# A change to a kernel

A Trainium2 kernel in raw Bass. Each change is traced through the code before it is run; then its result is given, and at the end why.

## The inputs

From the reference program:

~~~python
D_MODEL = 2048
BATCH = 1
SEQ = 256
DEPTH = 2
CHUNK = 64
Q_BLOCK = 128
EPS = 1e-6
M_HEADS = 4
M_DQK = 128
M_DV = 256
F_HEADS = 8
F_DH = 128
G_HEADS = 4
G_DK = 256
G_DV = 512
G_RANK = 16
G_TAU = 16.0
D_FF = 5632
CONV_W = 3
N_EVEN = (DEPTH + 1) // 2
N_ODD = DEPTH // 2
EVEN_SIZES = (M_HEADS * M_DQK, M_HEADS * M_DQK, M_HEADS * M_DV, M_HEADS * M_DV, 2 * M_HEADS,
              F_HEADS * F_DH, F_HEADS * F_DH, F_HEADS * F_DH, F_HEADS)
EVEN_IN = sum(EVEN_SIZES)
EVEN_OUT = M_HEADS * M_DV + F_HEADS * F_DH
ODD_SIZES = (G_HEADS * G_DK, G_HEADS * G_DK, G_HEADS * G_DV, G_HEADS * G_DV, G_RANK)
ODD_IN = sum(ODD_SIZES)
ODD_OUT = G_HEADS * G_DV
kernel_name = "hybrid_mlstm_fox_gla_convffn_block"
_drawn_inputs = setup_inputs
def setup_inputs(seed: int = 0) -> dict:
    key = jax.random.key(seed)
    ks = jax.random.split(key, 24)
    nrm = jax.random.normal
    d = D_MODEL
    x = nrm(ks[0], (BATCH, SEQ, d), jnp.float32)
    c = nrm(ks[1], (BATCH, d), jnp.float32)
    ada_w = nrm(ks[2], (DEPTH, d, 6 * d), jnp.float32) * (0.5 * d ** -0.5)
    ada_b = 0.02 * nrm(ks[3], (DEPTH, 6 * d), jnp.float32)
    norm_w = 1.0 + 0.05 * nrm(ks[4], (DEPTH, 4, d), jnp.float32)
    even_in_w = nrm(ks[5], (N_EVEN, d, EVEN_IN), jnp.float32) * d ** -0.5
    i_b = 0.1 * nrm(ks[6], (N_EVEN, M_HEADS), jnp.float32)
    f_b = jnp.linspace(3.0, 6.0, M_HEADS)[None, :] + 0.1 * nrm(ks[7], (N_EVEN, M_HEADS), jnp.float32)
    m_gate_b = jnp.concatenate([i_b, f_b], axis=-1)
    m_norm_w = 1.0 + 0.05 * nrm(ks[8], (N_EVEN, M_HEADS * M_DV), jnp.float32)
    fox_f_b = jnp.linspace(1.0, 4.0, F_HEADS)[None, :] + 0.1 * nrm(ks[9], (N_EVEN, F_HEADS), jnp.float32)
    even_out_w = nrm(ks[10], (N_EVEN, EVEN_OUT, d), jnp.float32) * EVEN_OUT ** -0.5
    odd_in_w = nrm(ks[11], (N_ODD, d, ODD_IN), jnp.float32) * d ** -0.5
    gla_a_w2 = nrm(ks[12], (N_ODD, G_RANK, G_HEADS * G_DK), jnp.float32) * G_RANK ** -0.5
    gla_a_b = 0.1 * nrm(ks[13], (N_ODD, G_HEADS * G_DK), jnp.float32)
    gla_norm_w = 1.0 + 0.05 * nrm(ks[14], (N_ODD, G_HEADS * G_DV), jnp.float32)
    odd_out_w = nrm(ks[15], (N_ODD, ODD_OUT, d), jnp.float32) * ODD_OUT ** -0.5
    ffn_in_w = nrm(ks[16], (DEPTH, d, 2 * D_FF), jnp.float32) * d ** -0.5
    ffn_conv_w = nrm(ks[17], (DEPTH, CONV_W, 1, 2 * D_FF), jnp.float32) * CONV_W ** -0.5
    ffn_conv_b = 0.02 * nrm(ks[18], (DEPTH, 2 * D_FF), jnp.float32)
    ffn_out_w = nrm(ks[19], (DEPTH, D_FF, d), jnp.float32) * D_FF ** -0.5
    return {"x": x, "c": c, "ada_w": ada_w, "ada_b": ada_b, "norm_w": norm_w,
            "even_in_w": even_in_w, "m_gate_b": m_gate_b, "m_norm_w": m_norm_w,
            "fox_f_b": fox_f_b, "even_out_w": even_out_w, "odd_in_w": odd_in_w,
            "gla_a_w2": gla_a_w2, "gla_a_b": gla_a_b, "gla_norm_w": gla_norm_w,
            "odd_out_w": odd_out_w, "ffn_in_w": ffn_in_w, "ffn_conv_w": ffn_conv_w,
            "ffn_conv_b": ffn_conv_b, "ffn_out_w": ffn_out_w}
def setup_inputs(seed=0):
    import zlib
    import numpy as np
    out = dict(_drawn_inputs(seed))
    spreads = {}
    factors = {'m_norm_w': 4.709, 'gla_a_b': 3.974, 'gla_norm_w': 3.87, 'ffn_conv_b': 3.638}
    for name, (base, spread) in spreads.items():
        noise = np.random.default_rng([zlib.crc32(name.encode()), seed]).standard_normal(out[name].shape)
        drawn = base * np.exp(spread * noise) if base else spread * noise
        out[name] = jnp.asarray(drawn.astype(out[name].dtype))
    for name, factor in factors.items():
        out[name] = (out[name] * factor).astype(out[name].dtype)
    return out
~~~

## The kernel

This version passes the check below. Parts that the changes do not touch are left out, as marked.

~~~python
from contextlib import ExitStack
import numpy as np
import concourse.bass as bass
from concourse import mybir
F32 = mybir.dt.float32
F32R = mybir.dt.float32r
U8 = mybir.dt.uint8
ALU = mybir.AluOpType
ACT = mybir.ActivationFunctionType
AX_X = mybir.AxisListType.X
P = 128
T = 256
TB = T // P
D = 2048
DK = D // P
EPS = 1e-6
LAYERS = 2
M_HEADS, M_DQK, M_DV = 4, 128, 256
F_HEADS, F_DH = 8, 128
G_HEADS, G_DK, G_DV, G_RANK, G_TAU = 4, 256, 512, 16, 16.0
# ... lines 21 to 26 stand in the diff
PIECES = D // P * (D // PIECE)
SECTIONS = 6 * LAYERS
# ... lines 29 to 33 left out
class Phase:
    def __init__(self, kind, layer, bodies, units, ada, group=0, dest=0, side=None, side0=0, ring=(0, 1)):
        self.kind, self.layer, self.bodies, self.units, self.ada = kind, layer, bodies, units, ada
        self.group, self.dest, self.side, self.side0 = group, dest, side, side0
        self.per_body = sum(ada)
        self.k_units = len(range(0, FF_GROUPS[group], 4)) if kind == "ff_down" else 4
# ... lines 40 to 46 stand in the diff
        self.n0, self.t0, self.a0, self.pairs = n, t, a, pairs
        self.end = n + self.bodies * self.units
        self.a_end = a + self.bodies * self.per_body
        self.closes = self.per_body > 0 and self.a_end % PIECES == 0
        pairs += 2 * self.bodies if self.kind == "ff_up" else 0
        return self.end, t + self.bodies * self.tiles, self.a_end, pairs
    def token_unit(self, j):
        if self.kind == "mixed" and j < 8:
            return j % 2, tail(self)[0][j // 2], j < 2, j >= 6
        tile, g = divmod(j, self.k_units)
        return tile, g, g == 0, g == self.k_units - 1
    def straight(self, i):
        first = self.a0 + i * self.per_body
        return (i < self.head or i >= self.bodies - self.peel
                or any(a % PIECES in (0, PIECES - 1) for a in range(first, first + self.per_body)))
PAIR, EARLY, ROWS, GAMMA, STORED, HEADS, ADA_SLOTS = (0, 1), (0, 1, 2, 3), 6, 4, (3, 7), (8, 9), 10
MQ, MK, MO, FQ, FK = 0, 4, 8, 16, 24
# ... lines 64 to 70 stand in the diff
              Phase("columns", 0, 2, 4, (2,) * 4, dest=MO, side="mlstm"),
              Phase("mixed", 0, 1, 16, (0, 0, 1, 1, 1, 2, 2, 2, 1, 1, 2, 2, 2, 1, 1, 1), ring=(0, 1, ROWS)),
              Phase("ff_up", 0, 8, 4, (1, 1, 1, 0), 0, ring=(0, 1, GAMMA)),
              Phase("ff_down", 0, 1, 16, down, 0, ring=(0, 1, GAMMA, GAMMA + 1)),
              Phase("ff_up", 0, 8, 4, (1, 1, 1, 0), 1, ring=(0, 1, GAMMA)),
# ... lines 76 to 82 stand in the diff
              Phase("mixed", 1, 1, 16, (0, 0, 0, 1, 2, 2, 2, 2, 0, 1, 2, 2, 2, 1, 1, 0), ring=HEADS + (0, 1)),
              Phase("ff_up", 1, 8, 4, no, 0), Phase("ff_down", 1, 1, 16, (1,) * 16, 0),
              Phase("ff_up", 1, 8, 4, no, 1), Phase("ff_down", 1, 1, 16, (1,) * 16, 1),
              Phase("ff_up", 1, 6, 4, no, 2), Phase("ff_down", 1, 1, 12, no * 3, 2)]
    state = (0, 0, 2 * PIECES, 0)
    for ph in phases:
        state = ph.place(*state)
        starts_gla = ph.side == "gla" and ph.side0 == 0
        ph.head = int(starts_gla or ph.sums or ph.norms or ph.kind in ("ff_up", "ff_down"))
# ... lines 92 to 107 left out
SCALAR_SCALES, VECTOR_SCALES = (0, 1, 2, 3, 4, 6), (5, 7)
S_R, S_RHO, S_EPS, S_WARM = 64, 66, 68, 69
# ... lines 110 to 117 left out
    for n, ph in enumerate(PHASES):
# ... lines 119 to 140 left out
V_AB = V_GNORM + G_HEADS * G_DV // P
V_GATEB = V_AB + G_HEADS * G_DK // P
# ... lines 143 to 145 left out
V_END = V_CONV + LAYERS * FF_TILES * (CONV_W + 1)
V_AT = 32 * T
REGION = V_AT + TB * D
# ... lines 149 to 155 left out
    def __init__(self, sem, start=0):
        self.sem, self.base, self.at, self.extra = sem, start, start, 0
# ... lines 158 to 176 left out
        ph.now = at
# ... lines 178 to 186 left out
def mlstm_steps(i, j):
    if j == 0:
        return [(i - 1, 1, 3)][:i] + [(i, 0, 0)]
# ... lines 190 to 196 stand in the diff
            return ctx.enter_context(nc.sbuf_tensor(name, shape, dt))
        def sem(name):
            return ctx.enter_context(nc.semaphore(name))
        def flat(ap):
            return ap.rearrange("p a t -> p (a t)")
# ... lines 202 to 204 left out
        region = sb("region", [P, REGION])
# ... lines 206 to 215 left out
        vec = sb("vec", [P, V_END])
# ... lines 217 to 219 left out
        ident = sb("ident", [P, P])
        ones = sb("ones", [P, T])
        causal = sb("causal", [P, TB, T])
        blocks = sb("blocks", [P, LEVELS + 1, P], U8)
        gates = sb("gates", [GATES, T])
# ... lines 225 to 228 left out
        values = split2(region[:, V_AT:REGION])
# ... lines 230 to 235 left out
        dot_junk = region[:, V_AT + 5 * T:V_AT + 7 * T]
        gamma_rows = region[0:DK, V_AT + 7 * T:V_AT + 7 * T + P]
        gamma_row = region[:, V_AT + 8 * T:V_AT + 16 * T]
# ... lines 239 to 244 stand in the diff
        def row(k, size=T, rows=GATES):
            return extra[0:rows, (1 + k) * T:(1 + k) * T + size]
# ... lines 247 to 279 left out
        def key_decays(b, tb):
# ... lines 281 to 285 left out
            first, n = half[:, :, 0:1, 0:1], P // (2 * b)
            at_ = first.offset + P // 2 - 1
# ... lines 288 to 293 stand in the diff
        s_lo = sem("lo_ready")
        s_unit = sem("unit_done")
        s_evac = sem("tile_evacuated")
        s_piece = [sem(f"piece_ready{j}") for j in range(ADA_SLOTS)]
        s_head = [sem(f"head_piece_ready{j}") for j in range(HEAD_SLOTS)]
        s_mac = sem("piece_summed")
        s_pair = sem("section_halves_added")
# ... lines 301 to 306 stand in the diff
        s_root = sem("root_ready")
        s_xt = sem("head_transposed")
# ... lines 309 to 313 left out
        s_hact = sem("head_act_ready")
# ... lines 315 to 325 left out
        s_na = sem("normed_by_scalar")
        s_nv = sem("normed_by_vector")
# ... lines 328 to 362 left out
        def _(sp):
            sp.dma_start(cond[:, :], c_dram.broadcast_to([P, D])).then_inc(s_in["c"], 16)
            sp.dma_start(x[:, :, :], x_dram).then_inc(s_in["x"], 16)
            sp.dma_start(ident[:, :], ident_dram).then_inc(s_in["ident"], 16)
            def load_unit(n, slot):
                src = w_dram[bass.ds(n, 1)].rearrange("a p n -> p (a n)")
                sp.dma_start(raw[:, slot, :], src).then_inc(s_raw[slot], 16)
            def load_piece(a, slot):
                src = ada_dram[bass.ds(a, 1)].rearrange("a p n -> p (a n)")
                sp.dma_start(pieces[slot], src).then_inc(s_piece[slot], 16)
            for kt in range(DK):
                for k in range(4):
                    at, slot = 4 * kt + k, (4 * kt + k) % HEAD_SLOTS
                    if at >= HEAD_SLOTS:
                        sp.wait_ge(s_mac, at - HEAD_SLOTS + 1)
                    src = ada_dram[PIECES * (1 - k // 2) + 2 * kt + k % 2]
# ... lines 379 to 384 stand in the diff
            for slot in EARLY[0:2]:
                load_piece(FIRST + slot, slot)
            sp.dma_start(causal[:, :, :], causal_dram).then_inc(s_in["causal"], 16)
            sp.dma_start(extra[:, :], blocks_dram).then_inc(s_in["blocks"], 16)
            for n in range(RAW_SLOTS):
# ... lines 390 to 395 stand in the diff
            load_unit(RAW_SLOTS, 0)
            def open_slots(number, ph, j):
                if number == 5 and j == 0:
                    sp.wait_ge(s["mlstm_scores_ready"], M_HEADS)
                    load_piece(OPENED[5, ROWS], ROWS)
                if number == 6 and j == 0:
                    sp.wait_ge(s_yg, CHUNKS + 1)
# ... lines 403 to 408 stand in the diff
                if number == 13 and j == 0:
                    sp.wait_ge(s_yg, 2 * (CHUNKS + 1))
                    load_piece(OPENED[13, GAMMA], GAMMA)
                if number == 15 and j == 7:
                    sp.wait_ge(s["gla_level_product"], 2 * (LEVELS + 1))
                    for slot in HEADS:
                        load_piece(OPENED[16, slot], slot)
                if number == 16 and j == 2:
                    sp.wait_ge(s["gla_attended"], G_HEADS)
                    for slot in PAIR:
                        load_piece(OPENED[16, slot], slot)
            for number, ph in enumerate(PHASES):
                def body(i, ph=ph, number=number):
                    ahead = piece_ahead(ph, ph.now)
                    k = 0
                    for j in range(ph.units):
                        n = unit(ph, i, j)
                        if not isinstance(n, int) or n + RAW_SLOTS + 1 < UNITS:
                            sp.wait_ge(s_lo, RAW_SLOTS + n + 2)
# ... lines 428 to 430 left out
                        for _ in range(ph.ada[j]):
                            a = ph.a0 + i * ph.per_body + k
                            if ahead[k] > 0:
                                sp.wait_ge(s_mac, a + 1)
                                load_piece(a + ahead[k], ph.ring[k % len(ph.ring)])
                            k += 1
                if ph.kind == "gates" and ph.layer == 1:
                    sp.wait_ge(s["mlstm_stored"], 2 + M_HEADS)
                    sp.wait_ge(s_mac, last_use(ROWS, PAUSE) + 1)
                    sp.dma_start(g_w2, w2_dram).then_inc(s["loaded_a_w2"], 16)
# ... lines 441 to 446 left out
            for k, (tb, at, size) in enumerate(X_PIECES):
                sp.wait_ge(s_x, UPDATES * (2 * LAYERS - 1) + k + 1)
                sp.dma_start(out_dram[:, tb, at:at + size], x[:, tb, at:at + size]).then_inc(s_store, 16)
            sp.wait_ge(s_store, 16 * len(X_PIECES))
        @block.scalar
        def _(sc):
# ... lines 453 to 463 left out
            def root(at_, scale=1.0, bias=0.0):
                sc.wait_ge(s_mean, means.step())
                sc.activation(at_, at_, ACT.Sqrt, bias=bias, scale=scale).then_inc(s_root, 1)
            def token_root(at, size):
                root(stat[:, at:at + size], 1.0 / D, stat[:, S_EPS:S_EPS + 1])
            def x_root(tb, size=1):
                sc.wait_ge(s_mean, means.step())
                sc.activation(stat[:, S_RHO + tb:S_RHO + tb + size], stat[:, S_SQUARES + tb:S_SQUARES + tb + size], ACT.Sqrt,
                              bias=stat[:, S_EPS:S_EPS + 1], scale=1.0 / D).then_inc(s_root, 1)
# ... lines 473 to 481 left out
            def pre_norm(ph):
                q = 2 * ph.layer + int(ph.kind == "ff_up")
                sh = 6 * ph.layer + 3 * int(ph.kind == "ff_up")
                def scaled(p):
# ... lines 486 to 488 left out
                    for kt in (2 * p, 2 * p + 1):
                        i_ = sc.activation(y[:, kt, :], bank[4 + p % 4][:, (kt % 2) * T:(kt % 2 + 1) * T], ACT.Identity,
                                           bias=mod[:, sh, kt:kt + 1], scale=alpha[:, kt:kt + 1])
                    i_.then_inc(s_na, 1)
                def high(p):
                    if p in VECTOR_SCALES:
                        sc.wait_ge(s_nv, len(VECTOR_SCALES) * (q - 1) + VECTOR_SCALES.index(p) + 1)
                    else:
                        sc.wait_ge(s_na, len(SCALAR_SCALES) * (q - 1) + SCALAR_SCALES.index(p) + 1)
# ... lines 498 to 505 left out
            def square_y(ph, chunk):
                m = 2 * ph.layer + int(ph.kind == "ff_down")
                for tb in range(TB):
                    if tb == 0:
                        sc.wait_ge(s_yt, CHUNKS * m + chunk + 1)
                    else:
                        sc.wait_ge(s_evac, 2 + ph.t0 + chunk + 1)
# ... lines 513 to 528 left out
            def gamma_row_dmas(ph, j):
                m = 2 * ph.layer + int(ph.kind == "ff_down")
                if j == 3:
                    sc.wait_ge(s_rows, m + 1)
                    sc.dma_start(row_dram.rearrange("a (k p) -> (a k) p", p=P), gamma_rows).then_inc(s_row_out, 16)
                if j == 5:
                    if ph.kind == "mixed":
                        sc.wait_ge(*((s["mlstm_stored"], 2 + M_HEADS) if ph.layer == 0 else (s["gla_stored"], G_HEADS)))
                    else:
                        sc.wait_ge(s_mac, ph.a0)
# ... lines 539 to 545 stand in the diff
                sc.wait_ge(s["gate_abs_exp"], 2)
                sc.activation(gate_t1, gate_t1, ACT.Ln, bias=1.0).then_inc(s["gate_log_ready"], 1)
# ... lines 548 to 590 left out
            def after_split(ph, i, j):
                if ph.side == "fox":
                    pair, r = fox_pair(ph, i, j)
                    for k in range(2):
                        done = 2 * pair + k + 1
                        if r == 1:
                            sc.wait_ge(s["fox_max_ready"], done)
                            for tb in range(TB):
                                l_ = fox_l(k)[:, tb, 0:seen(tb)]
                                i_ = sc.activation(l_, l_, ACT.Exp,
                                                   bias=column(4 * k + tb), accum_out=column(4 * k + 2 + tb))
# ... lines 602 to 609 left out
                if ph.side == "mlstm":
                    for of, k, step in mlstm_steps(i, j):
                        done = 2 * of + k + 1
                        if step == 0:
                            sc.wait_ge(s["fox_stored"], 2 + F_HEADS)
                            sc.wait_ge(s["mlstm_stored"], done)
                            sc.activation(m_q(k), u_tile(MQ + 2 * of + k), ACT.Copy,
                                          scale=float(M_DQK) ** -0.5).then_inc(s["mlstm_queries_staged"], 1)
                        if step == 1:
                            sc.wait_ge(s["mlstm_max_ready"], done)
                            for tb in range(TB):
                                sc.activation(column(8 * k + 4 + tb),
                                              stat[:, bass.ds(32 + tb * GATES + M_HEADS + 2 * of + k, 1)], ACT.Exp,
                                              bias=column(8 * k + tb), scale=-1.0)
# ... lines 624 to 636 left out
                if ph.side == "decay":
                    if j == 1:
# ... lines 639 to 641 left out
                        for dh in range(2):
                            z_ps, bias = bank[4][:, dh * T:(dh + 1) * T], vec[:, bass.ds(V_AB + 2 * i + dh, 1)]
                            sc.activation(region[:, bass.ds((GR + 8 + 2 * i + dh) * T, T)], z_ps, ACT.Identity,
                                          bias=bias)
# ... lines 646 to 844 left out
        def _(ve):
# ... lines 846 to 891 left out
            def x_update(chunk, tb):
                at = slice(chunk * 512, (chunk + 1) * 512)
                ve.scalar_tensor_tensor(out=x[:, tb, at], in0=yt[:, tb, at], scalar=stat[:, S_R + tb:S_R + tb + 1],
                                        in1=x[:, tb, at], op0=ALU.mult, op1=ALU.add).then_inc(s_x, 1)
            def pre_norm(ph):
                q = 2 * ph.layer + int(ph.kind == "ff_up")
                sh = 6 * ph.layer + 3 * int(ph.kind == "ff_up")
                def scaled(p):
# ... lines 900 to 903 left out
                    i_.then_inc(s_nv, 1)
# ... lines 905 to 929 left out
            def gamma_to_rows(ph):
                m = 2 * ph.layer + int(ph.kind == "ff_down")
                ve.wait_ge(s_gt, m + 1)
                ve.tensor_copy(gamma_rows, bank[4][0:DK, 0:P]).then_inc(s_rows, 1)
# ... lines 934 to 949 left out
            def sum_of_new_squares(m):
                ve.wait_ge(s_gsq, UPDATES * (m + 1))
                ve.tensor_reduce(stat[:, S_TOTAL:S_TOTAL + 4], split2(stat[:, S_DOT:S_DOT + 4 * CHUNKS], 4), AX_X,
                                 ALU.add).then_inc(s_v, own.tick())
# ... lines 954 to 965 left out
            def post_norm(ph, between):
# ... lines 967 to 971 left out
                ve.tensor_reduce(r, split2(stat[:, S_Y:S_Y + TB * CHUNKS]), AX_X, ALU.add).then_inc(s_mean, 1)
# ... lines 973 to 981 left out
                if last:
                    for k, (tb, at, size) in enumerate(X_PIECES):
                        x_at = x[:, tb, at:at + size]
                        ve.scalar_tensor_tensor(out=x_at, in0=yt[:, tb, at:at + size], scalar=r[:, tb:tb + 1], in1=x_at,
                                                op0=ALU.mult, op1=ALU.add).then_inc(s_x, 1)
# ... lines 987 to 999 left out
            def mid_low(ph, q, slot):
                ve.wait_ge(s_mh, ph.pairs + q + 1)
# ... lines 1002 to 1007 stand in the diff
                                        op1=ALU.subtract).then_inc(s_v, own.tick())
# ... lines 1009 to 1013 left out
                ve.tensor_copy(gate_rows[0:M_HEADS, :], gates[0:M_HEADS, :]).then_inc(s["gate_rows_ready"], 1)
# ... lines 1015 to 1017 left out
            def before_split(ph, i, j):
                if ph.side == "fox":
                    pair, r = fox_pair(ph, i, j)
                    if r == 0:
                        for k in range(2):
                            row_of(k, M_HEADS + 2 * pair + k).then_inc(s["fox_row_ready"], 1)
# ... lines 1024 to 1107 left out
            def after_split(ph, i, j):
                if ph.side == "fox":
                    pair, r = fox_pair(ph, i, j)
                    for k in range(2):
                        done = 2 * pair + k + 1
                        if r == 1:
                            ve.wait_ge(s_in["causal"], 16)
# ... lines 1115 to 1182 left out
            def mlstm_normed(i, k):
# ... lines 1184 to 1190 left out
                i_.then_inc(s["mlstm_stored"], 1)
# ... lines 1192 to 1229 left out
            def gate_work(ph, j):
                if ph.layer == 0:
# ... lines 1232 to 1236 left out
                    if j == 2:
                        mlstm_normed(1, 1)
                        ve.wait_ge(s["mlstm_stored"], 2 + M_HEADS)
# ... lines 1240 to 1266 left out
            ve.sem_inc(s_evac, 2)
# ... lines 1268 to 1270 left out
            ve.sem_inc(s["mlstm_stored"], 2)
# ... lines 1272 to 1283 left out
            def head_low(kt):
                ve.wait_ge(s_hhi, kt + 1)
                ve.tensor_tensor(act[:, kt, T:2 * T], y[:, kt, :], act[:, kt, 0:T].bitcast(F32),
# ... lines 1287 to 1292 stand in the diff
                    x_diag(0, tb)
                ve.wait_ge(s_cond, 1)
                for kt in range(DK):
# ... lines 1296 to 1301 left out
                    if kt == 0:
                        ve.wait_ge(s_in["vec"], 16)
# ... lines 1304 to 1312 left out
                for b in range(1, 8, 2):
                    if b < 7:
                        ve.wait_ge(s_hbank, b + 1)
                    else:
                        ve.wait_ge(s_slab, DK)
# ... lines 1318 to 1323 stand in the diff
                    split_next(ph, 0, 0)
                if ph.side == "fox" and ph.side0 == 0:
# ... lines 1326 to 1332 left out
                def body(i, ph=ph):
# ... lines 1334 to 1344 left out
                    for j in range(ph.units):
                        before_split(ph, i, j)
                        if not (ph.norms and first_body(i) and j == 0):
                            split_next(ph, i, j)
# ... lines 1349 to 1354 stand in the diff
                        if ph.kind == "ff_down" and first_body(i) and j == 0:
                            ff_product(last_up, 2 * last_up.bodies - 1, 1)
# ... lines 1357 to 1375 left out
                        tile_ps = bank[2 * (tile_no % 2)][:, 0:T]
# ... lines 1377 to 1379 left out
                        if ph.tokens and complete:
                            at_ = bass.ds(ph.dest + (i * ph.tiles + tile) * 512, 512)
                            for tb in range(TB):
# ... lines 1383 to 1385 left out
                                elif ph.kind == "ff_down" and ph.group > 0:
                                    i_ = ve.tensor_tensor(yt[:, tb, at_], yt[:, tb, at_], tok_ps, ALU.add)
                                else:
                                    i_ = ve.tensor_copy(yt[:, tb, at_], tok_ps)
# ... lines 1390 to 1398 stand in the diff
                        elif ph.kind == "columns":
                            ve.tensor_reduce(region[:, bass.ds((ph.dest + ph.units * i + j) * T, T)], tile_parts, AX_X,
                                             ALU.add).then_inc(s_evac, 1)
                        elif ph.kind == "ff_up":
# ... lines 1403 to 1409 left out
                            ve.wait_ge(s_evac, 2 + ph.t0 + i * ph.tiles + tile)
                            if ph.layer == 0:
                                ve.wait_ge(s_half, 2 * ph.pairs + 4 * i + j + 1)
                                ve.tensor_tensor(ff_sum, tile_ps, ff_half, ALU.add).then_inc(s_v, own.tick())
                            else:
                                ve.tensor_reduce(ff_sum, tile_parts, AX_X, ALU.add).then_inc(s_v, own.tick())
                            mine()
                            ve.tensor_scalar(out_, tile_sum, vec[:, bass.ds(ch + 2, 1)], vec[:, bass.ds(ch + 3, 1)],
                                             ALU.mult, ALU.add).then_inc(s_v, own.tick())
                            mine()
                            ve.scalar_tensor_tensor(out=out_[:, 1:T], in0=tile_sum[:, 0:T - 1],
                                                    scalar=vec[:, bass.ds(ch + 1, 1)], in1=out_[:, 1:T],
                                                    op0=ALU.mult, op1=ALU.add).then_inc(s_v, own.tick())
                            mine()
                            ve.scalar_tensor_tensor(out=out_[:, 2:T], in0=tile_sum[:, 0:T - 2],
                                                    scalar=vec[:, bass.ds(ch, 1)], in1=out_[:, 2:T],
                                                    op0=ALU.mult, op1=ALU.add).then_inc(s_evac, 1)
                        after_evac(ph, i, j)
# ... lines 1428 to 1436 stand in the diff
                if ph.kind in ("mixed", "columns") and ph.side in (None, "mlstm"):
# ... lines 1438 to 1459 left out
        def _(pe):
# ... lines 1461 to 1463 left out
            def head():
# ... lines 1465 to 1473 left out
                for kt in range(DK):
                    pe.wait_ge(s_raw[kt % RAW_SLOTS], 16 * (kt // RAW_SLOTS + 1))
                    pe.wait_ge(s_hn, kt + 1)
                    for c in range(DK):
                        i_ = pe.matmul(bank[c // 2][:, (c % 2) * T:(c % 2 + 1) * T],
                                       raw[:, kt % RAW_SLOTS, c * P:(c + 1) * P], y[:, kt, :],
                                       start=kt == 0 and c % 2 == 0, stop=kt == DK - 1 and c % 2 == 1)
                        if kt == DK - 1 and c % 2 == 1 and c < DK - 1:
                            i_.then_inc(s_hbank, 1)
# ... lines 1483 to 1488 stand in the diff
                        pe.wait_ge(s_yg, (CHUNKS + 1) * q + k - 1)
                    elif k == 2:
# ... lines 1491 to 1495 left out
            def x_transposes(q, p):
                pe.wait_ge(s_x, UPDATES * (q - 1) + TB * (p // 2 + 1))
                if p >= 4:
                    pe.wait_ge(s_na, len(SCALAR_SCALES) * (q - 1) + p - 3)
# ... lines 1500 to 1542 left out
            def mlstm_work(ph, i, j):
                for of, k, step in mlstm_steps(i, j):
                    done = 2 * of + k + 1
                    if step == 0:
                        pe.wait_ge(s["mlstm_stored"], done)
# ... lines 1548 to 1569 left out
            def product(h, lv):
# ... lines 1571 to 1577 left out
                for tb in range(TB if lv == 0 else 1):
                    for dh in range(2):
                        queries = by_block(g_q, tb) if lv == 0 else by_block(g_k, 1)
                        i_ = pe.matmul(dst[:, tb * P:(tb + 1) * P], by_block(g_k, tb)[:, dh, :], queries[:, dh, :],
# ... lines 1582 to 1590 stand in the diff
                        i_ = pe.matmul(bank[4][:, dh * T:(dh + 1) * T],
                                       g_w2[:, bass.ds((2 * i + dh) * P, P)], gates[:, :], start=True, stop=True)
# ... lines 1593 to 1627 left out
            pe.wait_ge(s_in["ident"], 16)
            head()
            for ph in PHASES:
# ... lines 1631 to 1636 stand in the diff
                    pe.wait_ge(s_diag, TB * (q + 1))
                    for p in range(4):
                        x_transposes(q, p)
                if ph.side == "fox" and ph.side0 == 0:
                    pe.wait_ge(s["gate_rows_ready"], 1)
                    for tb in range(TB):
                        i_ = pe.transpose(bank[7][:, tb * GATES:(tb + 1) * GATES], gate_rows[:, tb * P:(tb + 1) * P],
                                          ident[0:GATES, 0:GATES])
                    i_.then_inc(s["gate_transposed"], 1)
                def columns(ph, i, j, slot):
# ... lines 1647 to 1659 stand in the diff
                        w_hi = [hi[:, slot, k * P:(k + 1) * P] for k in two]
                        w_lo = [lo[:, slot, k * P:(k + 1) * P] for k in two]
# ... lines 1662 to 1670 left out
                def tokens(ph, i, j, slot):
                    tile, group, opens, closes = ph.token_unit(j)
                    tile_no = ph.t0 + tile
                    src = mid if ph.kind == "ff_down" else act
                    if opens:
                        pe.wait_ge(s_evac, ph.t0 + i * ph.tiles + tile + 1)
                    if ph.kind == "mixed" and first_body(i) and tile == 0:
                        pe.wait_ge(s["gated_lo_ready"], 4 * ph.layer + j // 2 + 1)
                    for q in range(4):
                        kt = 4 * group + q
                        if ph.kind == "ff_down" and first_body(i) and tile == 0:
                            pe.wait_ge(s_mid, ph.pairs - FF_GROUPS[ph.group] + kt + 1)
# ... lines 1683 to 1693 left out
                def body(i, ph=ph):
                    for j in range(ph.units):
# ... lines 1696 to 1701 stand in the diff
                            mlstm_sums(M_HEADS)
                        if ph.kind == "mixed" and ph.layer == 1 and j == 1:
                            gla_sums(G_HEADS)
                        if ph.sums and j == 1:
                            pe.wait_ge(s_gamma, 2 * ph.layer + int(ph.kind == "ff_down") + 1)
                            pe.transpose(bank[4][0:DK, 0:P], gamma[:, :], ident[:, :]).then_inc(s_gt, 1)
# ... lines 1708 to 1718 left out
def kernel(x, c, ada_w, ada_b, norm_w, even_in_w, m_gate_b, m_norm_w, fox_f_b, even_out_w, odd_in_w, gla_a_w2,
# ... lines 1720 to 1722 left out
    (x, c, ada_w, ada_b, norm_w, even_in_w, m_gate_b, m_norm_w, fox_f_b, even_out_w, odd_in_w, gla_a_w2, gla_a_b,
     gla_norm_w, odd_out_w, ffn_in_w, ffn_conv_w, ffn_conv_b, ffn_out_w) = (
        np.asarray(v) for v in (x, c, ada_w, ada_b, norm_w, even_in_w, m_gate_b, m_norm_w, fox_f_b, even_out_w,
# ... lines 1726 to 1734 stand in the diff
    for layer in range(LAYERS):
# ... lines 1736 to 1745 stand in the diff
            else:
                got = values_units(cols)
                units[n:n + len(got)] = got
# ... lines 1749 to 1752 left out
        for i in range(mixer.bodies):
            for j in range(mixer.units):
                chunk, group = mixer.token_unit(j)[0:2]
# ... lines 1756 to 1758 left out
        for tiles in FF_GROUPS:
# ... lines 1760 to 1764 left out
            got = row_units(ffn_out_w[layer][first * P:(first + tiles) * P]).reshape(-1, P, UNIT)
            units[n:n + len(got)] = got
# ... lines 1767 to 1772 stand in the diff
    conv = conv.transpose(4, 0, 3, 2, 1).reshape(P, -1)
    vec = np.zeros((P, V_END), np.float32)
# ... lines 1775 to 1787 left out
    causal = np.zeros((P, TB, T), np.float32)
# ... lines 1789 to 1793 left out
    for lv in range(1, LEVELS):
        size = 1 << (lv - 1)
        pairs = ((a // size % 2 == 0) & (b // size == a // size + 1))[:, np.arange(P) // size % 2 == 1]
# ... lines 1797 to 1802 stand in the diff
        "vectors": vec,
        "x_in": np.ascontiguousarray(x[0].reshape(TB, P, D).transpose(1, 0, 2)),
# ... lines 1805 to 1817 left out
~~~

## The check

Each version is built for the chip and then run in the instruction-level simulator with its race detector on. The run must end, and the outputs must be finite and agree with the reference within bounds. A version can fail by a data race, a semaphore race, a deadlock, NaN or inf, wrong values, a read of memory that it has not written, or a refusal by the build. The simulator fills memory that was never written with NaN and refuses most reads of bytes that still belong to an earlier tile.

## Change 1, to the kernel above

~~~diff
--- before.py
+++ after.py
@@ -21,6 +21,7 @@
 D_FF = 5632
 CONV_W = 3
 GATES = 16
+GATE_COLS = 32
 UNIT = DK * P
 RAW_SLOTS, SPLIT_SLOTS = 4, 2
 PIECE = 1024
@@ -40,7 +41,7 @@
         self.tokens = kind in ("values", "mixed", "ff_down")
         self.tiles = units // self.k_units if self.tokens else units
         self.sums = kind == "mixed" or (kind == "ff_down" and group == len(FF_GROUPS) - 1)
-        self.norms = (kind == "gates" and layer == 1) or (kind == "ff_up" and group == 0)
+        self.norms = (kind == "columns" and side == "decay") or (kind == "ff_up" and group == 0)
         self.ring = ring
         self.peel = self.head = 0
     def place(self, n, t, a, pairs):
@@ -64,7 +65,7 @@
 GQ, GK, GR = 0, 8, 16
 def plan():
     no, down = (0,) * 4, (2,) * 16
-    phases = [Phase("gates", 0, 1, 1, (0,)),
+    phases = [Phase("gates", 0, 0, 1, (0,)),
               Phase("values", 0, 1, 8, (2,) * 8, dest=M_HEADS * M_DV, ring=EARLY),
               Phase("columns", 0, 2, 4, (3,) * 4, dest=MQ, side="fox", ring=EARLY),
               Phase("values", 0, 1, 8, (3, 2) * 4, side="fox", side0=2, ring=EARLY),
@@ -76,7 +77,7 @@
               Phase("ff_down", 0, 1, 16, down, 1, ring=(0, 1, GAMMA, GAMMA + 1)),
               Phase("ff_up", 0, 6, 4, (1, 1, 1, 0), 2, ring=(0, 1, GAMMA)),
               Phase("ff_down", 0, 1, 12, (2, 2, 2, 2, 2, 2, 2, 1, 1, 2, 1, 1), 2, ring=(0, 1, ROWS)),
-              Phase("gates", 1, 1, 1, (0,)),
+              Phase("gates", 1, 0, 1, (0,)),
               Phase("columns", 1, 4, 4, (2, 1, 2, 1), dest=GQ, side="decay", ring=(0, 1, GAMMA)),
               Phase("values", 1, 2, 8, (0,) * 8, side="gla"),
               Phase("columns", 1, 2, 8, (0,) * 8, dest=GR, side="gla", side0=2),
@@ -190,7 +191,7 @@
     return [(i, 0, j), (i, 1, j - 1)]
 def first_body(i):
     return isinstance(i, int) and i == 0
-def program(nc, w_dram, head_dram, ada_dram, c_dram, vec_dram, x_dram, ident_dram, causal_dram, blocks_dram, w2_dram, row_dram,
+def program(nc, w_dram, gate_dram, head_dram, ada_dram, c_dram, vec_dram, x_dram, ident_dram, causal_dram, blocks_dram, w2_dram, row_dram,
             out_dram):
     with ExitStack() as ctx:
         def sb(name, shape, dt=F32):
@@ -239,6 +240,9 @@
         pieces = [piece[:, 0, :], piece[:, 1, :], yf[:, 0:PIECE], yf[:, PIECE:2 * PIECE],
                   gamma_row[:, 0:PIECE], gamma_row[:, PIECE:2 * PIECE], extra[:, :], yf[:, 2 * PIECE:3 * PIECE],
                   region[:, GQ * T:GQ * T + PIECE], region[:, GK * T:GK * T + PIECE]]
+        gate_sel = sb("gate_sel", [P, GATES])
+        gate_w = (region[:, V_AT + 9 * T:V_AT + 11 * T], flat(causal[:, :, :]))
+        gate_parts = (region[:, V_AT + 11 * T:V_AT + 12 * T], region[:, V_AT + T:V_AT + 2 * T])
         gate_t1 = region[0:GATES, MO * T:(MO + 1) * T]
         gate_t2 = region[0:GATES, (MO + 1) * T:(MO + 2) * T]
         gate_rows = extra[0:GATES, 0:T]
@@ -288,6 +292,8 @@
             return bass.AP(first.tensor, at_, [list(first.ap[0]), [P, 2], [-b, n], [-1, b]])
         def halves(ap, b, right):
             return ap.rearrange("p (n two c) -> p n two c", two=2, c=b)[:, :, right, :]
+        def gate_bank(layer):
+            return bank[(4, 1)[layer]]
         bank = [ctx.enter_context(nc.psum_tensor(f"bank{k}", [P, 512], F32)) for k in range(8)]
         s_raw = [sem(f"raw_ready{j}") for j in range(RAW_SLOTS)]
         s_hi = sem("hi_ready")
@@ -301,6 +307,12 @@
         s_mod = sem("section_stored")
         s_in = {k: sem(f"loaded_{k}") for k in ("c", "vec", "x", "ident", "causal", "blocks")}
         s_cond = sem("cond_ready")
+        s_gate_w = [sem(f"gate_weights_ready{k}") for k in range(LAYERS)]
+        s_gate_sel = sem("gate_selector_ready")
+        s_gate_parts = sem("gate_quarters_summed")
+        s_gate_copied = sem("gate_quarters_copied")
+        s_gate_sum = sem("gate_quarters_added")
+        s_gates = sem("gates_ready")
         s_ones = sem("ones_ready")
         s_v = sem("vector_step")
         s_mean = sem("mean_square_ready")
@@ -379,6 +391,8 @@
                     sp.dma_start(region[:, slot * PIECE:(slot + 1) * PIECE], src).then_inc(s_head[slot], 16)
                 if kt == 0:
                     sp.dma_start(vec[:, :], vec_dram).then_inc(s_in["vec"], 16)
+                if kt == 2:
+                    sp.dma_start(gate_w[0], gate_dram[0]).then_inc(s_gate_w[0], 16)
                 if kt >= RAW_SLOTS:
                     sp.wait_ge(s_slab, kt - RAW_SLOTS + 1)
                 sp.dma_start(raw[:, kt % RAW_SLOTS, :], head_dram[kt]).then_inc(s_raw[kt % RAW_SLOTS], 16)
@@ -390,6 +404,7 @@
                 sp.wait_ge(s_slab, DK - RAW_SLOTS + n + 1)
                 load_unit(n, n)
             sp.wait_ge(s_hact, DK)
+            sp.wait_ge(s_gate_parts, 1)
             for slot in EARLY[2:4]:
                 load_piece(FIRST + slot, slot)
             sp.wait_ge(s_lo, RAW_SLOTS + 1)
@@ -403,6 +418,8 @@
                     load_piece(OPENED[6, GAMMA], GAMMA)
                 if number == 7 and j == 0:
                     load_piece(OPENED[7, GAMMA + 1], GAMMA + 1)
+                    sp.wait_ge(s["mlstm_stored"], 2 + M_HEADS)
+                    sp.dma_start(gate_w[1], gate_dram[1]).then_inc(s_gate_w[1], 16)
                 if number == 11 and j == 0:
                     sp.wait_ge(s_evac, 2 + ph.t0)
                     load_piece(OPENED[11, ROWS], ROWS)
@@ -539,7 +556,7 @@
                     sc.wait_ge(s_row_out, 16 * (m + 1))
                     sc.dma_start(gamma_row, row_dram.broadcast_to([P, D])).then_inc(s_row, 16)
             def gate_ln():
-                sc.wait_ge(s_evac, 2 + 1)
+                sc.wait_ge(s_gates, 1)
                 sc.activation(gate_t1, gates[:, :], ACT.Abs).then_inc(s["gate_abs_exp"], 1)
                 sc.wait_ge(s["gate_abs_exp"], 1)
                 sc.activation(gate_t1, gate_t1, ACT.Exp, scale=-1.0).then_inc(s["gate_abs_exp"], 1)
@@ -1002,6 +1019,13 @@
                 at_ = bass.ds(q, 1)
                 ve.tensor_tensor(flat(mid[:, at_, T:2 * T]), ff_m[:, slot, :], flat(mid[:, at_, 0:T].bitcast(F32)),
                                  ALU.subtract).then_inc(s_mid, 1)
+            def copy_gate_parts(layer):
+                ve.wait_ge(s_gate_parts, layer + 1)
+                ve.tensor_copy(gate_parts[layer], gate_bank(layer)[:, 0:T]).then_inc(s_gate_copied, 1)
+            def add_gate_bias(layer):
+                ve.wait_ge(s_gate_sum, layer + 1)
+                bias = vec[0:GATES, V_GATEB:V_GATEB + 1] if layer == 0 else 0.0
+                ve.tensor_scalar(gates[:, :], gate_bank(layer)[0:GATES, T:2 * T], bias, None, ALU.add).then_inc(s_gates, 1)
             def gate_rows_ready():
                 ve.wait_ge(s["gate_log_ready"], 1)
                 ve.scalar_tensor_tensor(out=gate_t2, in0=gates[:, :], scalar=0.0, in1=gate_t1, op0=ALU.min,
@@ -1287,6 +1311,8 @@
                                  ALU.subtract).then_inc(s_hact, 1)
             def head():
                 ve.wait_ge(s_in["ident"], 16)
+                ve.tensor_reduce(gate_sel[:, :], ident[:, :].rearrange("p (q c) -> p c q", q=4)[:, 0:GATES, :], AX_X,
+                                 ALU.add).then_inc(s_gate_sel, 1)
                 for tb in range(TB):
                     x_sum(tb)
                     rooted(stat[:, S_RHO + tb:S_RHO + tb + 1])
@@ -1318,6 +1344,7 @@
                     at = (FQ + 2 * b) * T
                     ve.tensor_copy(region[:, at:at + 2 * T], bank[b][:, :]).then_inc(s_hev, 1)
             head()
+            copy_gate_parts(0)
             for ph in PHASES:
                 if ph.norms:
                     pre_norm(ph)
@@ -1349,6 +1376,8 @@
                         after_split(ph, i, j)
                         if ph.kind == "values" and ph.layer == 0 and ph.side is None and j == 1:
                             gate_rows_ready()
+                        if ph.side == "decay" and first_body(i) and j == 1:
+                            add_gate_bias(1)
                         if ph.kind == "ff_up" and not (first_body(i) and j < 2):
                             q = 2 * i + (j // 2 - 1)
                             (ff_product if j % 2 == 0 else mid_low)(ph, q, (j // 2 + 1) % 2)
@@ -1390,9 +1419,6 @@
                                 if ph.sums and tb == 0:
                                     i_.then_inc(s_yt, 1)
                             i_.then_inc(s_evac, 1)
-                        elif ph.kind == "gates":
-                            bias = vec[0:GATES, V_GATEB:V_GATEB + 1] if ph.layer == 0 else 0.0
-                            ve.tensor_scalar(gates[:, :], tile_ps[0:GATES], bias, None, ALU.add).then_inc(s_evac, 1)
                         elif ph.kind == "columns" and ph.layer == 0:
                             ve.tensor_copy(region[:, bass.ds((ph.dest + ph.units * i + j) * T, T)], tile_ps)\
                               .then_inc(s_evac, 1)
@@ -1428,9 +1454,13 @@
                         if ph.sums and ph is not PHASES[-1] and j in late_gamma(ph):
                             for tb in range(TB):
                                 dot_x(ph, late_gamma(ph).index(j), tb)
+                        if ph.side == "decay" and first_body(i) and j == 0:
+                            copy_gate_parts(1)
                         for more in range(1, ph.ada[j]):
                             sum_piece(k + more)
                         k += ph.ada[j]
+                        if ph.kind == "values" and ph.layer == 0 and ph.side is None and j == 0:
+                            add_gate_bias(0)
                 per = OWN.get((ph.kind, ph.side), 0) + (4 if ph.kind == "ff_up" else 0)
                 if ph.kind == "ff_down" and ph.sums and ph is not PHASES[-1]:
                     per += TB * (CHUNKS - 1)
@@ -1483,6 +1513,18 @@
                     i_.then_inc(s_slab, 1)
                 pe.wait_ge(s_hact, DK)
                 pe.wait_ge(s_hea, 1)
+            def gate_quarters(layer, groups):
+                for r in groups:
+                    for c in range(4):
+                        kt = 4 * r + c
+                        i_ = pe.matmul(gate_bank(layer)[32 * c:32 * (c + 1), 0:T],
+                                       gate_w[layer][:, kt * GATE_COLS:(kt + 1) * GATE_COLS], y[:, kt, :],
+                                       start=r == 0, stop=r == 3)
+                return i_
+            def add_gate_quarters(layer):
+                pe.wait_ge(s_gate_copied, layer + 1)
+                pe.matmul(gate_bank(layer)[0:GATES, T:2 * T], gate_sel[:, :], gate_parts[layer], start=True, stop=True)\
+                  .then_inc(s_gate_sum, 1)
             def keep_busy(q):
                 for k in range(4):
                     if k < 2:
@@ -1582,9 +1624,9 @@
                                        start=dh == 0, stop=dh == 1)
                 i_.then_inc(s["gla_level_product"], 1)
             def decay_work(ph, i, j):
-                if j == 0:
+                if j == int(first_body(i)):
                     pe.wait_ge(s["loaded_a_w2"], 16)
-                    pe.wait_ge(s_evac, 2 + ph.t0)
+                    pe.wait_ge(s_gates, 2)
                     if not first_body(i):
                         pe.wait_ge(s["gla_gate_log_steps"], 3 * i)
                     for dh in range(2):
@@ -1631,6 +1673,9 @@
                 if ph is PHASES[1]:
                     pe.wait_ge(s_hea, 4)
                     pe.wait_ge(s_hev, 4)
+                    pe.wait_ge(s_gate_w[0], 16)
+                    pe.wait_ge(s_gate_sel, 1)
+                    gate_quarters(0, range(4)).then_inc(s_gate_parts, 1)
                 if ph.norms:
                     q = 2 * ph.layer + int(ph.kind == "ff_up")
                     keep_busy(q)
@@ -1647,13 +1692,23 @@
                     pe.wait_ge(s_evac, ph.t0 + i * ph.tiles + j + 1)
                     both = bank[2 * ((ph.t0 + j) % 2)][:, :]
                     dst = both[:, 0:T]
-                    two_forms = ph.kind == "gates" or (ph.layer == 0 and ph.kind != "ff_up")
+                    two_forms = ph.layer == 0 and ph.kind != "ff_up"
                     for kt in range(0, DK, 2):
                         if first_body(i) and j == 0 and ph.norms:
                             q = 2 * ph.layer + int(ph.kind == "ff_up")
                             for p in {2: (4, 5), 4: (6,), 6: (7,)}.get(kt, ()):
                                 x_transposes(q, p)
+                            if ph.side == "decay" and kt == 8:
+                                pe.wait_ge(s_gate_w[1], 16)
+                                pe.wait_ge(s_na, len(SCALAR_SCALES) * (q - 1) + 4)
+                                gate_quarters(1, (0, 1))
+                            if ph.side == "decay" and kt == 12:
+                                pe.wait_ge(s_na, len(SCALAR_SCALES) * (q - 1) + 5)
+                                pe.wait_ge(s_nv, len(VECTOR_SCALES) * (q - 1) + 1)
+                                gate_quarters(1, (2,))
                             pe.wait_ge(s_act, 8 * (q - 1) + kt // 2 + 1)
+                        if ph.side == "decay" and first_body(i) and j == 1 and kt == DK // 2:
+                            add_gate_quarters(1)
                         if ph.side == "gla" and kt == DK // 2:
                             gla_midway(ph, i, j)
                         two = (kt, kt + 1)
@@ -1696,6 +1751,13 @@
                         slot = (ph.n0 + j) % SPLIT_SLOTS
                         pe.wait_ge(s_lo, RAW_SLOTS + unit(ph, i, j) + 1)
                         (tokens if ph.tokens else columns)(ph, i, j, slot).then_inc(s_unit, 1)
+                        if ph.side == "decay" and first_body(i) and j == 0:
+                            q = 2 * ph.layer
+                            pe.wait_ge(s_na, len(SCALAR_SCALES) * q)
+                            pe.wait_ge(s_nv, len(VECTOR_SCALES) * q)
+                            gate_quarters(1, (3,)).then_inc(s_gate_parts, 1)
+                        if ph.kind == "values" and ph.layer == 0 and ph.side is None and j == 0:
+                            add_gate_quarters(0)
                         if ph.side is not None:
                             {"fox": fox_work, "mlstm": mlstm_work, "decay": decay_work, "gla": gla_work}[ph.side](ph, i, j)
                         if ph.kind == "mixed" and ph.layer == 0 and j == 0:
@@ -1726,9 +1788,9 @@
                                 odd_in_w, gla_a_w2, gla_a_b, gla_norm_w, odd_out_w, ffn_in_w, ffn_conv_w,
                                 ffn_conv_b, ffn_out_w))
     even, odd = even_in_w[0], odd_in_w[0]
-    parts = [[("gates", (3072, 3080), (6152, 6160)), ("values", (5128, 6152)),
+    parts = [[("values", (5128, 6152)),
               ("columns", (0, 512), (512, 1024)), ("values", (1024, 2048)), ("columns", (2048, 3072))],
-             [("gates", (6144, 6160)), ("columns", (0, 1024), (1024, 2048)), ("values", (2048, 4096)),
+             [("columns", (0, 1024), (1024, 2048)), ("values", (2048, 4096)),
               ("columns", (4096, 6144))]]
     units = np.zeros((UNITS, P, UNIT), np.float32)
     n = 0
@@ -1736,10 +1798,7 @@
         w = (even, odd)[layer]
         for kind, *spans in parts[layer]:
             cols = np.concatenate([w[:, a:b] for a, b in spans], axis=1)
-            if kind == "gates":
-                units[n].reshape(P, DK, P)[:, :, 0:GATES] = cols.reshape(DK, P, GATES).transpose(1, 0, 2)
-                n += 1
-            elif kind == "columns":
+            if kind == "columns":
                 for k in range(0, cols.shape[1], P):
                     units[n] = columns_unit(cols, slice(k, k + P))
                     n += 1
@@ -1767,6 +1826,9 @@
             n += len(got)
             first += tiles
     assert n == UNITS
+    gate_w = np.zeros((LAYERS, P, DK, GATE_COLS), np.float32)
+    for layer, cols in enumerate((np.concatenate([even[:, 3072:3080], even[:, 6152:6160]], axis=1), odd[:, 6144:6160])):
+        gate_w[layer, :, :, 0:GATES] = cols.reshape(DK, P, GATES).transpose(1, 0, 2)
     ada = ada_w.reshape(LAYERS, 2, PIECE, 6, DK, P).transpose(0, 3, 4, 1, 5, 2).reshape(-1, P, PIECE)
     conv = np.concatenate([ffn_conv_w.reshape(LAYERS, CONV_W, 2, D_FF // P, P),
                            ffn_conv_b.reshape(LAYERS, 1, 2, D_FF // P, P)], axis=1)
@@ -1797,6 +1859,7 @@
         blocks[:, lv] = np.concatenate([pairs, pairs[::-1]], axis=1)
     arrays = {
         "w_units": units,
+        "gate_units": gate_w.reshape(LAYERS, P, DK * GATE_COLS),
         "head_units": np.ascontiguousarray(even[:, 3080:5128].reshape(DK, P, D)),
         "ada_pieces": np.ascontiguousarray(ada),
         "c_row": np.ascontiguousarray(c),
~~~

### Trace

1. Hunks in order.
- Constants and Phase: `GATE_COLS = 32`. `norms` moves to the decay columns phase. Both "gates" phases get 0 bodies.
- Program: `gate_dram` is a new parameter. New SBUF is `gate_sel` [P,16], plus aliases `gate_w` (region V_AT+9T..11T; causal) and `gate_parts` (V_AT+11T..12T; V_AT+T..2T). PSUM is bank 4 for layer 0 and bank 1 for layer 1. There are seven new semaphores.
- SP: weights load at kt 2 and at phase 7; a `s_gate_parts` wait is added before EARLY[2:4].
- Scalar: `gate_ln` waits on `s_gates`.
- Vector: selector, copy, bias; the old evacuation branch is gone.
- PE: `gate_quarters`, `add_gate_quarters`; `decay_work` in the first body moves to j 1; `two_forms` shrinks.
- Host: `parts` loses the gates entries and `gate_units` is added.

2. Shapes. `gate_w.reshape(LAYERS, P, DK * GATE_COLS)` gives 512 columns; region 2T is 512 and causal is TB*T = 512. The load for kt 15 reads columns 480..511. The dictionary order (w, gate, head) equals the signature order. Legal.

3. Quarter arithmetic. For c = 0..3 the output is bank[32c:32c+32, 0:256], with lhsT [128,32] and rhs [128,256]. The starts 0, 32, 64, 96 are the column tile starts the Trainium skill's TensorE page allows. `start=r == 0` fires once per quadrant, and the PSUM page confines the clearing to bank x quadrant, so four open groups do not clear each other. Weight columns 16..31 are zero, so every partition of the copy is finite.

4. Selector. Ident viewed as "p c q" with q=4, c=32 and summed over q gives 1 where p % 32 == c, for c < 16. The product [16,256] adds the four quarters. Its `start=True` in columns T:2T clears bits of quadrant 0 only, after the quarters were copied (`pe.wait_ge(s_gate_copied, layer + 1)`). Columns 0:T are not accumulated again. Right.

5. Bank 4, layer 0. Do head readers still hold it? PE waits `s_hea` 4 and `s_hev` 4 first, then weights and selector. Vector reads after `s_gate_parts` 1; PE writes again after `s_gate_copied` 1; Vector reads after `s_gate_sum` 1. Fox transposes need `gate_rows_ready`, which needs `gate_log_ready`, hence `s_gates` 1. Every bank handoff between engines has a semaphore.

6. y in layer 0. `EARLY` slots 2 and 3 are yf[0:2*PIECE]. The load used to need `s_hact` behind the `s_slab` waits; now it needs `s_gate_parts` 1 as well, incremented by the last quarter matmul. PE can reach that without SP's later loads. Closed.

7. Region aliases in layer 0. Head pieces fill region slots up to V_AT if HEAD_SLOTS is 8; that constant is left out. PHASES[1] stores at dest 1024: tb 0 at V_AT+4T..8T, tb 1 at V_AT+12T..16T. `gate_w[0]` and `gate_parts[0]` occupy 9T..12T, beside them. The next values phase (dest 0) writes 8T..12T by Vector, after Vector itself has waited `s_gate_sum` 1. Piece slot GAMMA (8T..12T) opens at phase 6. Whether a head scratch lies at 9T..12T when the kt 2 load starts is in left-out lines; the `s_mac` waits in front of that load order it behind Vector's early work if HEAD_SLOTS is 8.

8. Order in the first values phase. Vector after `head()` copies; at j 0 it ends with `add_gate_bias(0)`; at j 1 `gate_rows_ready` waits for Scalar. PE after unit 0 issues `add_gate_quarters(0)`, whose copy is earlier in Vector's stream. Scalar's `gate_ln` call is left out: a place ahead of its j 0 split would block Vector's j 0 split; a place after that split works. The printed lines show no cycle.

9. Counts after removing two tiles and units. t0 of phase 1 becomes 0: PE waits `s_evac` 1, and the initial increment is 2. The hard-coded `2 + 1` is the one replaced. Unit n0 is now a multiple of 4 everywhere (8, 4*2, 8, ...), and the slot formulas on `ph.n0 + j` hold. Phase numbers stay because the empty phases remain, so `OPENED` keys and `PHASES[1]` hold. SP's `g_w2` load hangs on `ph.kind == "gates"` outside the body, so it still happens. How the loop helper treats 0 bodies is left out.

10. causal as weights. SP waits `mlstm_stored` 2+4 = 6 in phase 7 before overwriting. Fox is older: mlstm step 0 on Scalar waits all of `fox_stored`. The printed readers are thus finished. Whether GLA reads causal is not printed; it has its own `blocks` masks.

11. Layer 1 norm waits, q = 2. At kt 8: `s_na` 6+4 covers pairs 0..3, kt 0..7. At kt 12: `s_na` 11 covers pair 4 and `s_nv` 2+1 covers pair 5, kt 8..11. After j 0: `s_na` 12 and `s_nv` 4 cover pairs 6 and 7. `SCALAR_SCALES` has six entries and `VECTOR_SCALES` two, so the numbers fit. The transposes for p 4..7 are issued at kt 2, 4, 6, ahead of these waits.

12. Bank 1. Column tiles use banks 0 and 2. Previous token evacuations precede `s_x`, which `x_transposes` waits for. The next values phase could write bank 1, but PE has waited `s_gates` 2 by then, so Vector's read is over.

13. Cycle at decay body 0? PE unit j 0 completes, quarters (3) raise `s_gate_parts` to 2; Vector evacuates j 0, copies, then splits in j 1. PE enters j 1 and at kt 8 waits `s_gate_copied` 2, then raises `s_gate_sum` to 2. Vector adds the bias before evacuating j 1, giving `s_gates` 2; PE's `decay_work` at j 1 then writes z, and Scalar's `j == 1` step reads it. A cycle would need Vector's `after_split` at j 1 to wait on that z ahead of `add_gate_bias(1)`; its lines are left out. Scalar's printed z step is itself at j 1.

14. `gate_parts[1]` at V_AT+T..2T. Slot GAMMA starts at 8T, z results lie at 24T..32T, and values come a phase later, after Vector's wait on `s_gate_sum` 2. y in layer 1 is read until quarters (3); Vector waits for them in the copy, and Scalar's decay work follows PE's z.

15. bank 4 for z at j 1: PE has waited `s_na` 12, so Scalar's norm read of bank 4 is finished. `add_gate_bias` has one PSUM input and an SBUF output, legal.

16. Weighing: no printed line yields a fault. The riskiest new access is PE's late read of y against piece loads and scratch, closed by `sp.wait_ge(s_gate_parts, 1)` and in layer 1 by Scalar's wait for PE's z. The remaining doubt is in unseen lines: Scalar's `gate_ln` place, Vector's decay step at j 1, and a head scratch under `gate_w[0]`. The forecast is a pass.

Verdict before the run: it passes the check (chance of passing: 76 in 100).

### Result

The version passed the check. It also gave the right result on a Trainium2 chip.

## Why change 1 passed

A near version failed with a data race:

~~~text
RaceCondition: Single-core race (core 0)
READ(y) without proper synchronization with prior op WRITE(y) that updates piece_ready2 to 16, but this READ only waited on piece_ready2 >= 0. The prior op is SDMA packets on HWDGE queue of SP (qSPDynamicHW) engines 0,1,2,3,4,5,6,7,8,9,10,11,12,13,14,15 (#93 on engine 0).
Prior Instruction I-219 :  SP DMACopy wait:S[head_act_ready]>=16 out=[dt.float32@y_set:[[4096, 128], [1, 1024]]] in=[dt.float32@ada_pieces_set+8650752:[[1024, 128], [1, 1024]]] queue=qSPDynamicHW mode=Copy oob_is_err=True cce_op=AluOpType.bypass single_packet=False ant_dge_precooked=True  update:S[piece_ready2]+=16
[cut]
~~~

From that version to this one:

~~~diff
--- before.py
+++ after.py
@@ -405,4 +405,5 @@
                 load_unit(n, n)
             sp.wait_ge(s_hact, DK)
+            sp.wait_ge(s_gate_parts, 1)
             for slot in EARLY[2:4]:
                 load_piece(FIRST + slot, slot)
~~~

The piece slots 2 and 3 are `yf[0:PIECE]` and `yf[PIECE:2 * PIECE]`, the first 2048 columns of y, which hold kt 0 to 7. The new `gate_quarters(0, range(4))` reads `y[:, kt, :]` on PE for all 16 kt, after the head. `s_hact` only tells SP that `head_low` has made its low halves from y, and the earlier `s_slab` waits cover the slab matmuls. Neither counts the new gate matmuls.

The near version went straight from `sp.wait_ge(s_hact, DK)` to `load_piece`. Its message shows that: I-219 waits only on `head_act_ready` >= 16 and writes 1024 elements per partition at the start of y, raising `piece_ready2`. The reader is not named; it is likely a gate quarter matmul with kt 0 to 3. The message speaks of a READ that did not wait for the DMA; equally, nothing made the DMA wait for the READ.

`sp.wait_ge(s_gate_parts, 1)` closes it, because `then_inc(s_gate_parts, 1)` sits on the last quarter matmul. The Trainium skill's TensorE page says matmuls start and end in program order, so that one increment covers all 16 reads. The load comes after it for slot 3 too. PE needs none of the loads behind the wait to get there, so no cycle forms. The deciding rule, that a DMA may overwrite y only after a wait that covers all its earlier readers, comes from the code and the message.

The trace in hindsight. The forecast was right. Step 6 decided it: it found that the early slots lie in y, that the `s_slab` waits and `s_hact` had been enough before, and that the last quarter matmul raises `s_gate_parts`. Recounted: `s_na` 10, 11 and 12 and `s_nv` 3 and 4 in step 11, 9T to 12T in step 7, and 32-partition quadrants in step 3. 

Steps 7, 8, 9, 10 and 13 leaned on left-out lines: HEAD_SLOTS, the place of `gate_ln`, loops with 0 bodies, GLA and `causal`, and Vector's decay step at j 1. The pass settles them for this version in the simulator; the right result on the chip came from the run there.

To carry over. When a change adds a late reader of a buffer that also serves as a DMA slot, check that the issuing queue waits on that reader's own semaphore, or on one that cannot be raised before that reader is complete, before the reload, since the older waits may count only the earlier readers.
